# Release condition for the staged weight units in the Winograd feed-forward jobs

A Trainium2 kernel in raw Bass, reviewed for correctness before it was run.

## The reference

~~~python
import jax, jax.numpy as jnp
from jax import lax
import numpy as np
D_MODEL = 1024
BATCH = 1
SEQ = 128
DEPTH = 1
DEC_BATCH = 1
DEC_SEQ = 512
PAST_LEN = 128
GRID_W = 64
HEAD_DIM = 64
A_HEADS = 8
A_KV_HEADS = 2
A_WINDOW = 128
A_BLOCK = 128
B_HEADS = 8
NA_ROWS = 8
NA_COLS = 16
D_FF = -(-8 * D_MODEL // (3 * 256)) * 256
ROPE_BASE = 10000.0
RMS_EPS = 1e-6
NEG = -1e30
A_Q = A_HEADS * HEAD_DIM
A_KV = A_KV_HEADS * HEAD_DIM
B_W = B_HEADS * HEAD_DIM
D_IN = A_Q + 2 * A_KV + 3 * B_W + 2 * D_MODEL
SPLITS = [A_Q, A_Q + A_KV, A_Q + 2 * A_KV, A_Q + 2 * A_KV + B_W,
          A_Q + 2 * A_KV + 2 * B_W, A_Q + 2 * A_KV + 3 * B_W,
          A_Q + 2 * A_KV + 3 * B_W + D_MODEL]
kernel_name = "hybrid_dit_window_natten_prefix_step"
def rmsnorm(x, g):
    xf = x.astype(jnp.float32)
    y = xf * lax.rsqrt(jnp.mean(xf * xf, axis=-1, keepdims=True) + RMS_EPS)
    return (y * g.astype(jnp.float32)).astype(x.dtype)
def ada_mod(cvec, w_ada_l, b_ada_l):
    m = jax.nn.silu(cvec) @ w_ada_l + b_ada_l
    return jnp.split(m, 6, axis=-1)
def modulate(h, shift, scale):
    return h * (1 + scale) + shift
def rope_axis(x, pos):
    half = x.shape[-1] // 2
    inv_freq = 1.0 / (ROPE_BASE ** (jnp.arange(half, dtype=jnp.float32) / half))
    ang = pos.astype(jnp.float32)[:, None] * inv_freq[None, :]
    cos = jnp.cos(ang)[:, None, :]
    sin = jnp.sin(ang)[:, None, :]
    xf = x.astype(jnp.float32)
    x1, x2 = xf[..., :half], xf[..., half:]
    return jnp.concatenate([x1 * cos - x2 * sin, x2 * cos + x1 * sin], axis=-1).astype(x.dtype)
def rope_2d(x):
    n = x.shape[1]
    t = jnp.arange(n)
    d2 = HEAD_DIM // 2
    return jnp.concatenate([rope_axis(x[..., :d2], t // GRID_W), rope_axis(x[..., d2:], t % GRID_W)], axis=-1)
def project(h, w_in_l, qn_a, kn_a, qn_b, kn_b):
    u = h @ w_in_l
    qa, ka, va, qb, kb, vb, ga, gb = jnp.split(u, SPLITS, axis=-1)
    lead = h.shape[:-1]
    qa = rmsnorm(qa.reshape(*lead, A_HEADS, HEAD_DIM), qn_a)
    ka = rmsnorm(ka.reshape(*lead, A_KV_HEADS, HEAD_DIM), kn_a)
    va = va.reshape(*lead, A_KV_HEADS, HEAD_DIM)
    qb = rmsnorm(qb.reshape(*lead, B_HEADS, HEAD_DIM), qn_b)
    kb = rmsnorm(kb.reshape(*lead, B_HEADS, HEAD_DIM), kn_b)
    vb = vb.reshape(*lead, B_HEADS, HEAD_DIM)
    return qa, ka, va, qb, kb, vb, ga, gb
def merge_out(ya, yb, ga, gb, w_out_a_l, w_out_b_l, w_o_l):
    return (jax.nn.sigmoid(ga) * (ya @ w_out_a_l) + jax.nn.sigmoid(gb) * (yb @ w_out_b_l)) @ w_o_l
def swiglu(h, wg, wu, wd):
    return (jax.nn.silu(h @ wg) * (h @ wu)) @ wd
def ctx_attention(q, k, v, sink):
    b, l, h, d = q.shape
    kv = k.shape[2]
    g = h // kv
    m = k.shape[1]
    qg = q.reshape(b, l, kv, g, d)
    s = jnp.einsum('blkgd,bmkd->bkglm', qg, k).astype(jnp.float32) * (d ** -0.5)
    if sink is not None:
        s_sink = jnp.broadcast_to(sink.reshape(kv, g)[None, :, :, None, None].astype(jnp.float32), (b, kv, g, l, 1))
        s = jnp.concatenate([s, s_sink], axis=-1)
    p = jax.nn.softmax(s, axis=-1)[..., :m].astype(v.dtype)
    return jnp.einsum('bkglm,bmkd->blkgd', p, v).reshape(b, l, h * d)
def window_attention(q, k, v, ck, cv, sink):
    b, n, h, d = q.shape
    kv = k.shape[2]
    g = h // kv
    nb = n // A_BLOCK
    lc = ck.shape[1]
    qb = q.reshape(b, nb, A_BLOCK, kv, g, d)
    pad = ((0, 0), (A_BLOCK, A_BLOCK), (0, 0), (0, 0))
    kp = jnp.pad(k, pad).reshape(b, nb + 2, A_BLOCK, kv, d)
    vp = jnp.pad(v, pad).reshape(b, nb + 2, A_BLOCK, kv, d)
    kb = jnp.concatenate([kp[:, :nb], kp[:, 1:nb + 1], kp[:, 2:]], axis=2)
    vb = jnp.concatenate([vp[:, :nb], vp[:, 1:nb + 1], vp[:, 2:]], axis=2)
    qpos = jnp.arange(n).reshape(nb, A_BLOCK)
    kpos = (jnp.arange(nb)[:, None] - 1) * A_BLOCK + jnp.arange(3 * A_BLOCK)[None, :]
    kq = kpos[:, None, :]
    valid = (jnp.abs(qpos[:, :, None] - kq) <= A_WINDOW) & (kq >= 0) & (kq < n)
    scale = d ** -0.5
    s_loc = jnp.einsum('bnqkgd,bnskd->bnkgqs', qb, kb).astype(jnp.float32) * scale
    s_loc = jnp.where(valid[None, :, None, None], s_loc, NEG)
    s_ctx = jnp.einsum('bnqkgd,blkd->bnkgql', qb, ck).astype(jnp.float32) * scale
    s_sink = jnp.broadcast_to(sink.reshape(kv, g)[None, None, :, :, None, None].astype(jnp.float32), (b, nb, kv, g, A_BLOCK, 1))
    p = jax.nn.softmax(jnp.concatenate([s_loc, s_ctx, s_sink], axis=-1), axis=-1)
    p_loc = p[..., :3 * A_BLOCK].astype(v.dtype)
    p_ctx = p[..., 3 * A_BLOCK:3 * A_BLOCK + lc].astype(v.dtype)
    out = jnp.einsum('bnkgqs,bnskd->bnqkgd', p_loc, vb) + jnp.einsum('bnkgql,blkd->bnqkgd', p_ctx, cv)
    return out.reshape(b, n, h * d)
def neighbourhood_attention(q, k, v, ck, cv, rpb):
    b, n, h, d = q.shape
    rows_n = n // GRID_W
    wr = min(NA_ROWS, rows_n)
    s_len = wr * GRID_W
    rq = jnp.arange(rows_n)
    rs = jnp.clip(rq - wr // 2, 0, rows_n - wr)
    rows = rs[:, None] + jnp.arange(wr)[None, :]
    kg = k.reshape(b, rows_n, GRID_W, h, d)[:, rows].reshape(b, rows_n, s_len, h, d)
    vg = v.reshape(b, rows_n, GRID_W, h, d)[:, rows].reshape(b, rows_n, s_len, h, d)
    qg = q.reshape(b, rows_n, GRID_W, h, d)
    cq = jnp.arange(GRID_W)
    cs = jnp.clip(cq - NA_COLS // 2, 0, GRID_W - NA_COLS)
    kcol = jnp.arange(s_len) % GRID_W
    krow = jnp.repeat(rows, GRID_W, axis=1)
    col_valid = (kcol[None, :] >= cs[:, None]) & (kcol[None, :] < cs[:, None] + NA_COLS)
    dr = krow - rq[:, None] + (NA_ROWS - 1)
    dc = jnp.clip(kcol[None, :] - cq[:, None], -(NA_COLS - 1), NA_COLS - 1) + (NA_COLS - 1)
    bias = jnp.transpose(rpb[:, dr[:, None, :], dc[None, :, :]], (1, 0, 2, 3))
    scale = d ** -0.5
    s_loc = jnp.einsum('brqhd,brshd->brhqs', qg, kg).astype(jnp.float32) * scale + bias.astype(jnp.float32)[None]
    s_loc = jnp.where(col_valid[None, None, None], s_loc, NEG)
    s_ctx = jnp.einsum('brqhd,blhd->brhql', qg, ck).astype(jnp.float32) * scale
    p = jax.nn.softmax(jnp.concatenate([s_loc, s_ctx], axis=-1), axis=-1)
    p_loc = p[..., :s_len].astype(v.dtype)
    p_ctx = p[..., s_len:].astype(v.dtype)
    out = jnp.einsum('brhqs,brshd->brqhd', p_loc, vg) + jnp.einsum('brhql,blhd->brqhd', p_ctx, cv)
    return out.reshape(b, n, h * d)
def setup_inputs(seed: int = 0) -> dict:
    key = jax.random.key(seed)
    ks = jax.random.split(key, 26)
    f32 = jnp.float32
    nrm = lambda k, s: jax.random.normal(k, s, dtype=f32)
    return {
        "x_prompt": nrm(ks[0], (BATCH, SEQ, D_MODEL)),
        "x_sample": nrm(ks[1], (DEC_BATCH, DEC_SEQ, D_MODEL)),
        "cache_a_k": nrm(ks[2], (DEC_BATCH, DEPTH, PAST_LEN, A_KV_HEADS, HEAD_DIM)),
        "cache_a_v": nrm(ks[3], (DEC_BATCH, DEPTH, PAST_LEN, A_KV_HEADS, HEAD_DIM)),
        "cache_b_k": nrm(ks[4], (DEC_BATCH, DEPTH, PAST_LEN, B_HEADS, HEAD_DIM)),
        "cache_b_v": nrm(ks[5], (DEC_BATCH, DEPTH, PAST_LEN, B_HEADS, HEAD_DIM)),
        "c": nrm(ks[6], (DEC_BATCH, D_MODEL)),
        "c_ctx": nrm(ks[7], (D_MODEL,)),
        "w_ada": nrm(ks[8], (DEPTH, D_MODEL, 6 * D_MODEL)) * (0.5 * D_MODEL ** -0.5),
        "b_ada": nrm(ks[9], (DEPTH, 6 * D_MODEL)) * 0.02,
        "g_attn": 1.0 + 0.05 * nrm(ks[10], (DEPTH, D_MODEL)),
        "w_in": nrm(ks[11], (DEPTH, D_MODEL, D_IN)) * D_MODEL ** -0.5,
        "q_norm_a": 1.0 + 0.05 * nrm(ks[12], (DEPTH, HEAD_DIM)),
        "k_norm_a": 1.0 + 0.05 * nrm(ks[13], (DEPTH, HEAD_DIM)),
        "q_norm_b": 1.0 + 0.05 * nrm(ks[14], (DEPTH, HEAD_DIM)),
        "k_norm_b": 1.0 + 0.05 * nrm(ks[15], (DEPTH, HEAD_DIM)),
        "sink_a": nrm(ks[16], (DEPTH, A_HEADS)),
        "rpb_b": 0.1 * nrm(ks[17], (DEPTH, B_HEADS, 2 * NA_ROWS - 1, 2 * NA_COLS - 1)),
        "w_out_a": nrm(ks[18], (DEPTH, A_Q, D_MODEL)) * A_Q ** -0.5,
        "w_out_b": nrm(ks[19], (DEPTH, B_W, D_MODEL)) * B_W ** -0.5,
        "w_o": nrm(ks[20], (DEPTH, D_MODEL, D_MODEL)) * D_MODEL ** -0.5,
        "g_ffn": 1.0 + 0.05 * nrm(ks[21], (DEPTH, D_MODEL)),
        "w_gate": nrm(ks[22], (DEPTH, D_MODEL, D_FF)) * D_MODEL ** -0.5,
        "w_up": nrm(ks[23], (DEPTH, D_MODEL, D_FF)) * D_MODEL ** -0.5,
        "w_down": nrm(ks[24], (DEPTH, D_FF, D_MODEL)) * D_FF ** -0.5,
    }
def reference(x_prompt, x_sample, cache_a_k, cache_a_v, cache_b_k, cache_b_v, c, c_ctx,
              w_ada, b_ada, g_attn, w_in, q_norm_a, k_norm_a, q_norm_b, k_norm_b,
              sink_a, rpb_b, w_out_a, w_out_b, w_o, g_ffn, w_gate, w_up, w_down):
    xp = x_prompt
    xs = x_sample
    ak_list, av_list, bk_list, bv_list = [], [], [], []
    for l in range(DEPTH):
        sh1, sc1, gt1, sh2, sc2, gt2 = ada_mod(c_ctx, w_ada[l], b_ada[l])
        h = modulate(rmsnorm(xp, g_attn[l]), sh1, sc1)
        qa, ka, va, qb, kb, vb, ga, gb = project(h, w_in[l], q_norm_a[l], k_norm_a[l], q_norm_b[l], k_norm_b[l])
        ya = ctx_attention(qa, ka, va, sink_a[l])
        yb = ctx_attention(qb, kb, vb, None)
        xp = xp + gt1 * merge_out(ya, yb, ga, gb, w_out_a[l], w_out_b[l], w_o[l])
        xp = xp + gt2 * swiglu(modulate(rmsnorm(xp, g_ffn[l]), sh2, sc2), w_gate[l], w_up[l], w_down[l])
        ak_list.append(ka)
        av_list.append(va)
        bk_list.append(kb)
        bv_list.append(vb)
        sh1, sc1, gt1, sh2, sc2, gt2 = [m[:, None, :] for m in ada_mod(c, w_ada[l], b_ada[l])]
        h = modulate(rmsnorm(xs, g_attn[l]), sh1, sc1)
        qa, ka, va, qb, kb, vb, ga, gb = project(h, w_in[l], q_norm_a[l], k_norm_a[l], q_norm_b[l], k_norm_b[l])
        qa = rope_2d(qa)
        ka = rope_2d(ka)
        ya = window_attention(qa, ka, va, cache_a_k[:, l], cache_a_v[:, l], sink_a[l])
        yb = neighbourhood_attention(qb, kb, vb, cache_b_k[:, l], cache_b_v[:, l], rpb_b[l])
        xs = xs + gt1 * merge_out(ya, yb, ga, gb, w_out_a[l], w_out_b[l], w_o[l])
        xs = xs + gt2 * swiglu(modulate(rmsnorm(xs, g_ffn[l]), sh2, sc2), w_gate[l], w_up[l], w_down[l])
    new_a_k = jnp.stack(ak_list, axis=1)
    new_a_v = jnp.stack(av_list, axis=1)
    new_b_k = jnp.stack(bk_list, axis=1)
    new_b_v = jnp.stack(bv_list, axis=1)
    return (xp, xs, new_a_k, new_a_v, new_b_k, new_b_v)
_drawn_inputs = setup_inputs
def setup_inputs(seed=0):
    import zlib
    import numpy as np
    out = dict(_drawn_inputs(seed))
    spreads = {}
    factors = {'cache_a_k': 7.559,
     'cache_a_v': 6.153,
     'cache_b_k': 5.789,
     'cache_b_v': 4.335,
     'q_norm_a': 8.0,
     'q_norm_b': 8.0,
     'sink_a': 64.0,
     'rpb_b': 8.0,
     'g_ffn': 3.932}
    for name, (base, spread) in spreads.items():
        noise = np.random.default_rng([zlib.crc32(name.encode()), seed]).standard_normal(out[name].shape)
        drawn = base * np.exp(spread * noise) if base else spread * noise
        out[name] = __import__('jax').numpy.asarray(drawn.astype(out[name].dtype))
    for name, factor in factors.items():
        out[name] = (out[name] * factor).astype(out[name].dtype)
    return out
~~~

## The kernel before

This version failed with a data race:

~~~text
RaceCondition: Single-core race (core 0)
READ(stage) without proper synchronization with prior op WRITE(stage) that updates stage_in1 to 256, but this READ only waited on stage_in1 >= 240. The prior op is SDMA packets on HWDGE queue of SP (qSPDynamicHW) engines 0,1,2,3,4,5,6,7,8,9,10,11,12,13,14,15 (#144 on engine 0).
Prior Instruction I-311 :  SP DMACopy wait:S[lo_S2]>=1 out=[dt.float32@stage_set+1024:[[4096, 128], [1, 1024]]] in=[dt.float32@w_main_set+7995392:[[1024, 128], [1, 1024]]] queue=qSPDynamicHW mode=Copy oob_is_err=True cce_op=AluOpType.bypass single_packet=False ant_dge_precooked=True  update:S[stage_in1]+=16
Current Instruction I-1983 : ACT Activation wait:S[pe_unit]>=56 out=[dt.float32r@w_hi_set+3072:[[4096, 128], [1, 512]]] in=[dt.float32@stage_set+1536:[[4096, 128], [1, 512]], 0, 1, 0] func=ActivationFunctionType.Copy  update:S[hi_A22]++1
~~~

Parts that the change does not touch are left out, as marked.

~~~python
import numpy as np
import concourse.bass as bass
from concourse import mybir
from contextlib import ExitStack, contextmanager
P = 128
D_MODEL, D_FF = 1024, 2816
CTX, LAT = 128, 512
T = CTX + LAT
TH = T // 2
KT = D_MODEL // P
GRID_W, HD = 64, 64
ROWS = LAT // GRID_W
A_HEADS, B_HEADS = 8, 8
NA_ROWS, NA_COLS = 8, 16
NEG = -1e30
BIG = 3.0e38
RMS_EPS = 1e-6
SCALE = HD ** -0.5
B_COL0 = [0, 8, 24, 40]
B_NCOL = [24, 32, 32, 24]
RING = 4
N_QKV = 18
U_GATE = N_QKV
N_GATE = 8
N_GATE_ATT = 7
U_OUT = U_GATE + N_GATE
U_MERGE = U_OUT + 4
U_WO = U_MERGE + 12
U_FFN = U_WO + KT
FF_PARTS = [8, 8, 6]
N_UNITS = U_FFN + sum(2 * f + KT for f in FF_PARTS)
SHIFT1, SCALE1, GATE1, SHIFT2, SCALE2, GATE2 = range(6)
N_STD = 3
LEFT = ("A11", "S1", "A12", "S4", "S2", "S3", "A22")
LEFT_AT = {"A11": (0, 0), "A12": (0, 512), "S2": (1, 0), "S1": (1, 512), "S3": (2, 0), "S4": (2, 512), "A22": (3, 0)}
BANK_OF = {"A11": 4, "S1": 5, "A12": 6, "S4": 7, "S2": 0, "S3": 1, "A22": 2}
FF_FIRST = [sum(FF_PARTS[:part]) for part in range(len(FF_PARTS))]
JOBS = []
# ... lines 39 to 41 left out
JOB_UNIT = U_FFN + 2 * N_STD
# ... lines 43 to 61 left out
def order_of(j):
    return ("A11", "S1", "A12") + (("S4", "S2") if starts_down(j) else ("S2", "S4")) + ("S3", "A22")
def jobs_before(part):
    return sum(p < part for p, _, _ in JOBS)
# ... lines 66 to 70 left out
V_BADA, V_GATTN, V_GFFN, V_GAIN, V_SINK, N_VEC = 0, 48, 56, 64, 68, 76
C_IDENT, C_HEADS, C_ONE, C_SEL, C_COS, C_SIN, C_MASK, N_CONST = 0, 128, 130, 131, 133, 645, 1157, 1669
ADA_GRP, ADA_N = 4, 2 * P
QA, KA, QB, KB = 0, 4, 5, 9
N_QK = 13
B_QA, B_KV, B_QB, B_KB, B_VB = range(5)
BLOCKS = [(0, 4, 512), (4, 2, 256), (6, 4, 512), (10, 4, 512), (14, 4, 512)]
N_ACC = 5 * len(BLOCKS)
BANKS = [3, 0, 1, 2, 5, 4, 6, 7]
def acc_bank(b, i):
    return BANKS[(5 * b + i) % 8]
TR_QA, TR_KA, TR_QB, TR_KB, N_TR = 0, 5, 7, 12, 17
TURN_QA, TURN_QB, TURN_KB = [1, 2, 7, 3, 0], [5, 4, 6, 5, 4], [0, 1, 2, 0, 1]
ST_QA, ST_KA, ST_QB, ST_KB, N_STAT = 0, 40, 50, 90, 130
# ... lines 85 to 101 left out
def hybrid_dit_program(nc, x_t, c_t, w_ada1, w_ada, w_main, vecs, consts, cache_ka,
                       cache_va, cache_kb, cache_vb, rpb, y_t, new_ka, new_va, new_kb, new_vb):
    F32, F32R = mybir.dt.float32, mybir.dt.float32r
    ALU, ACT = mybir.AluOpType, mybir.ActivationFunctionType
    ds = bass.ds
    ctx = ExitStack()
    with ctx:
        def sb(name, shape, dt=F32, scope=ctx):
            return scope.enter_context(nc.sbuf_tensor(name, shape, dt))
        def sem(name):
            return ctx.enter_context(nc.semaphore(name))
# ... lines 113 to 156 left out
        H_U = H_C21
# ... lines 158 to 184 left out
            vf_flat = vf[:, :, :].rearrange("p a t -> p (a t)")
            tq = [vf_flat[:, i * 512:(i + 1) * 512] for i in range(5)]
            tka = vf_flat[:, 2560:3200]
            qk_flat = qk[:, :, :].rearrange("p a t -> p (a t)")
            cbc_late = [qk_flat[:, 0:1024], cossin[:, :]]
            late_unit = [qk_flat[:, 1024:2048], vf_flat[:, 1920:2944]]
            junk_late = qk_flat[:, 2048:3072]
            ada1_st = ([qk[:, :, :].rearrange("p a t -> p (a t)")[:, i * 2048:(i + 1) * 2048] for i in range(4)]
                       + [vf[:, :, :].rearrange("p a t -> p (a t)")[:, 0:2048]])
        with ExitStack() as s2:
            sb("x_place", [P, KT * T], scope=s2)
            y_hi = sb("y_hi", [P, KT, T], F32R, scope=s2)
            y_lo = sb("y_lo", [P, KT, T], F32R, scope=s2)
            m_hi = sb("m_hi", [P, KT, T], F32R, scope=s2)
            m_lo = sb("m_lo", [P, KT, T], F32R, scope=s2)
            s3_second = sb("s3_second", [P, 512], scope=s2)
            t_hi, t_lo = (m[:, :, :].rearrange("p k (h t) -> p (k h) t", h=2) for m in (m_hi, m_lo))
        with ExitStack() as s3:
            y23_hi, y23_lo = sb("y23_hi", [P, 4, T], F32R, scope=s3), sb("y23_lo", [P, 4, T], F32R, scope=s3)
            sb("y_hi_first", [P, 2, T], scope=s3)
            b1, t1_sb = sb("b1", [P, 4, T], scope=s3), sb("t1_sb", [P, 4, TH], scope=s3)
            sb("y_lo_first", [P, 2, T], scope=s3)
            b2, t2_sb = sb("b2", [P, 4, T], scope=s3), sb("t2_sb", [P, 4, TH], scope=s3)
            h_full = [(b1 if k < 4 else b2)[:, k % 4, :] for k in range(KT)]
        ps = ctx.enter_context(nc.psum_tensor("ps", [P, 8, 512], F32))
        ident, heads1, one1 = cst[:, C_IDENT:C_IDENT + P], cst[:, C_HEADS:C_HEADS + 2], cst[:, C_ONE:C_ONE + 1]
        sel = cst[:, C_SEL:C_SEL + 2]
        def slot_ps(s):
            return ps[:, 2 * s:2 * s + 2, 0:TH]
        def halves(tile):
            return tile.rearrange("p (a b) -> p a b", a=2)
        consts_in = sem("consts_in")
        c_in, cst_in = sem("c_in"), sem("cst_in")
        x_in = [sem(f"x_in{i}") for i in range(KT)]
        cache_in = sem("cache_in")
        stage_in = [sem(f"stage_in{i}") for i in range(RING)]
        bias_in = [sem(f"bias_in{i}") for i in range(4)]
        ada1_in = [sem(f"ada1_in{i}") for i in range(ADA1_SLOTS)]
        ada2_in = [sem(f"ada2_in{i}") for i in range(ADA2_SLOTS + 2)]
        xr_in = sem("xr_in")
        out_kv = sem("out_kv")
        out_y = sem("out_y")
        eps_set = sem("eps_set")
        c_tanh = sem("c_tanh")
        c_ready = sem("c_ready")
        cpad_zero, cbc_copied = sem("cpad_zero"), sem("cbc_copied")
        ada_pe, ada_copied, ada_t = sem("ada_pe"), sem("ada_copied"), sem("ada_t")
        ada_dve = sem("ada_dve")
        mod1 = sem("mod1")
        mod2 = sem("mod2")
        sq_done = sem("sq_done")
        sum_done = sem("sum_done")
        x1_done, sum2_done, wo_half = sem("x1_done"), sem("sum2_done"), sem("wo_half")
        rms_ss, rms_sqrt, rms_rec, rms_bc, rbc_done = (sem(n) for n in
                                                       ("rms_ss", "rms_sqrt", "rms_rec", "rms_bc", "rbc_done"))
        xn_done, h32_done, hhi_done, h_ready = (sem(n) for n in ("xn_done", "h32_done", "hhi_done", "h_ready"))
        hi_done, lo_done, pe_unit = sem("hi_done"), sem("lo_done"), sem("pe_unit")
        act_read = sem("act_read")
        dve_read = sem("dve_read")
        acc_done, qsq_done, ss_done, stat_sqrt, qn_done = (sem(n) for n in ("acc_done", "qsq_done", "ss_done", "stat_sqrt", "qn_done"))
        tr_done, tr_used, stat_ready = sem("tr_done"), sem("tr_used"), sem("stat_ready")
        cbc_moved = sem("cbc_moved")
        v_out, v_in = sem("v_out"), sem("v_in")
        v_grid = nc.dram_tensor("v_grid", [LAT, 512], F32, kind="Internal").ap()
        rope_done = sem("rope_done")
        bb_zero = sem("bb_zero")
        score_done, ttr_done, exp_done, norm_done, t_done, pt_done, pv_done, o_done = (
            sem(n) for n in ("score_done", "ttr_done", "exp_done", "norm_done", "t_done", "pt_done", "pv_done", "o_done"))
        yhi_done, y_ready = sem("yhi_done"), sem("y_ready")
        cbc_ready, m32_done, mhi_done, m_ready = (sem(n) for n in ("cbc_ready", "m32_done", "mhi_done", "m_ready"))
        tanh_done, a32_done, ahi_done, a_ready = (sem(n) for n in ("tanh_done", "a32_done", "ahi_done", "a_ready"))
        x_out = sem("x_out")
        r_done, r_out = sem("r_done"), [sem(f"r_out{i}") for i in range(4)]
        y1_sum, y1_hi, y1_lo, y23_sum, y23_hi_done, y23_lo_done, y4_sum, y4_hi, y4_lo = (
            sem(n) for n in ("y1_sum", "y1_hi", "y1_lo", "y23_sum", "y23_hi_done", "y23_lo_done", "y4_sum", "y4_hi", "y4_lo"))
        left_hi, left_lo, left_used = ({op: sem(f"{kind}_{op}") for op in LEFT} for kind in ("hi", "lo", "used"))
        s1_sum, s2_sum, s3_sum, s4_sum = (sem(f"s{i}_sum") for i in (1, 2, 3, 4))
        s3_in = sem("s3_in")
        s1_own, s2_own, s3_own, s4_own = (sem(f"s{i}_own") for i in (1, 2, 3, 4))
        t_sum, t_hi_done, t_ready = sem("t_sum"), sem("t_hi_done"), sem("t_ready")
        p1_copied, gate_used, c11_done, v_done, c22_done, c12_done, c21_done = (
            sem(n) for n in ("p1_copied", "gate_used", "c11_done", "v_done", "c22_done", "c12_done", "c21_done"))
        dve_own = sem("dve_own")
        PAIRS = [(mixer, t, blk) for mixer in "AB" for t in range(4) for blk in range(5)]
        N_PAIRS = len(PAIRS)
        FIRST_B = N_PAIRS // 2
        def score_parts(mixer, t, blk, hh):
            r = slice(hh * HD, (hh + 1) * HD)
            if mixer == "A":
                k = qk[r, KA, :]
                if blk == 0:
                    return [(384, k[:, 0:CTX])]
                n = blk - 1
                keys = [k[:, CTX + 128 * (n - 1):CTX + 128 * n]] if n else []
                keys += [cka[r, :], k[:, CTX + 128 * n:CTX + 128 * min(n + 2, 4)]]
                at, parts = 512 - sum(x.shape[1] for x in keys), []
                for x in keys:
                    parts.append((at, x))
                    at += x.shape[1]
                return parts
            k = qk[r, KB + t, :]
            if blk == 0:
                return [(0, k[:, 0:CTX])]
            c0, n = B_COL0[blk - 1] * ROWS, B_NCOL[blk - 1] * ROWS
            return [(0, ckb[r, t, :]), (128, k[:, CTX + c0:CTX + c0 + n])]
        def columns(mixer, t, blk):
            parts = score_parts(mixer, t, blk, 0)
            return parts[0][0], parts[-1][0] + parts[-1][1].shape[1]
        def value_parts(mixer, t, blk, hh):
            lo = columns(mixer, t, blk)[0]
            if mixer == "A":
                c = slice(hh * HD, (hh + 1) * HD)
                if blk == 0:
                    return [(lo, P, va[:, 0, c])]
                n = blk - 1
                tiles = ([va[:, n, c]] if n else []) + [cva[:, c], va[:, n + 1, c]]
                tiles += [va[:, n + 2, c]] if n < 3 else []
                return [(lo + P * i, P, v) for i, v in enumerate(tiles)]
            c = slice(t * P + hh * HD, t * P + (hh + 1) * HD)
            if blk == 0:
                return [(0, P, vb[:, 0, c])]
            ctxp = [(0, P, cvb[:, c])]
            if blk == 1:
                return ctxp + [(192, P, vb[:, 1, c]), (128, 64, vbh[:, 0, c])]
            if blk == 4:
                return ctxp + [(128, P, vb[:, 3, c]), (256, 64, vbh[:, 1, c])]
            return ctxp + [(128, P, vb[:, blk - 1, c]), (256, P, vb[:, blk, c])]
        GATE_FIRST = 3
        GATE_STEPS, due = [], 0
        for p in range(N_PAIRS):
            due += N_GATE_ATT * KT - GATE_FIRST
            GATE_STEPS.append([])
            while due >= N_PAIRS and GATE_FIRST + sum(map(len, GATE_STEPS)) < N_GATE_ATT * KT:
                step = divmod(GATE_FIRST + sum(map(len, GATE_STEPS)), KT)
                if step[1] == 0 and GATE_STEPS[-1]:
                    break
                GATE_STEPS[-1].append(step)
                due -= N_PAIRS
        def gate_steps(p):
            return GATE_STEPS[p]
        SPLIT_HI_LATER, SPLIT_LO_LATER = 1, 2
        def ada2_sum(p):
            n = p - 1 if p < FIRST_B else p - FIRST_B - 1 + 2 * ADA2_A
            if p in (0, FIRST_B) or (p < FIRST_B and n >= 2 * ADA2_A) or n >= 2 * (N_ADA2 - ADA2_QKV):
                return None
            return ADA2_QKV + n // 2, n % 2
        ADA2_LATE = ADA2_QKV + ADA2_A
        def ada2_slot(a):
            return a % ADA2_SLOTS if a < ADA2_QKV else 3 + a % 2 if a < ADA2_LATE else ADA2_SLOTS + (a - ADA2_LATE) % 2
        def ada2_unit(a):
            if a >= ADA2_LATE:
                return late_unit[(a - ADA2_LATE) % 2]
            return x[:, ada2_slot(a) * 1024:(ada2_slot(a) + 1) * 1024]
        def ada2_arrived(a):
            return 16 * sum(ada2_slot(b) == ada2_slot(a) for b in range(a + 1))
        def gate_ended(p):
            return next((g for g, k in gate_steps(p) if k == KT - 1), None) if p >= 0 else None
        def grid_cols(tile):
            return tile[:, CTX:T].rearrange("p (c r) -> p r c", r=ROWS)
        def ada_bank(k):
            return 6 + k % 2 if k >= 2 else 2 + k
        X_BY_SP, X_BY_ACT = (0, 2, 4, 5, 6, 7), (1, 3)
        def load_x(eng, k):
            eng.dma_start(x[:, k * T:(k + 1) * T], x_t[:, k, :]).then_inc(x_in[k], 16)
        def left_stage(op, j):
            n = job_half(j) * P
            if op == "S3":
                return (s3_sb, s3_second)[j % 2][:, 0:n]
            slot = (JOB_UNIT + 2 * j + (op in ("S1", "A22"))) % RING
            at = n if op in ("A12", "S4", "A22") else 0
            return stage[:, slot, at:at + n]
        def left_place(op, j):
            slot, at = LEFT_AT[op]
            return slot, at + (j % 2 * 512 if op == "A22" else 0)
        def sum_made(op, j):
            n = sum_number(j)
            if sums_by_vector(j):
                return {"S1": s1_own, "S2": s2_own, "S3": s3_own, "S4": s4_own}[op], n
            return {"S1": s1_sum, "S2": s2_sum, "S3": s3_sum, "S4": s4_sum}[op], 16 * n
        def unit_arrived(u):
            return stage_in[u % RING], 16 * (u // RING + 1)
        def unit_used(u):
            if u < JOB_UNIT:
                return lo_done, u + 1
            j, second = divmod(u - JOB_UNIT, 2)
            return left_lo["S2" if second else "S4"], j + 1
        def slot_free(op, j):
            if op == "A22" and j == 1 or j == 0:
                return pe_unit, U_FFN + {0: 3, 1: 4, 2: 5, 3: 6}[LEFT_AT[op][0]]
            return left_used[op], j - 1 if op == "A22" else j
        block = ctx.enter_context(nc.Block())
        @block.sync
        def _(sp):
            def load_unit(u, slot):
                sp.dma_start(stage[:, slot, :], w_main[u, :, :]).then_inc(stage_in[slot], 16)
            UNIT_AFTER_ADA = {2: 1, 3: 2, 5: 3}
            def load_ada1(k):
                if k >= ADA1_SLOTS:
                    sp.wait_ge(ada_pe, k - ADA1_SLOTS + 1)
                sp.dma_start(ada1_st[k % ADA1_SLOTS], w_ada1[k, :, :]).then_inc(ada1_in[k % ADA1_SLOTS], 16)
            for k in X_BY_SP:
                load_x(sp, k)
            load_ada1(0)
            load_unit(0, 0)
            for k in range(1, KT):
                load_ada1(k)
                if k in (2, 3, 5):
                    load_unit(UNIT_AFTER_ADA[k], UNIT_AFTER_ADA[k])
                if k == ADA1_SLOTS:
                    for dst, src in ((cossin[:, :], consts[:, C_COS:C_COS + 2 * LAT]), (amask[:, :], consts[:, C_MASK:C_MASK + 512]), (cka[:, :], cache_ka), (cva[:, :], cache_va),
                                     (ckb[:, :, :], cache_kb), (cvb[:, :], cache_vb)):
                        sp.dma_start(dst, src).then_inc(cache_in, 16)
            for u in range(RING, 2 * RING):
                sp.wait_ge(lo_done, u - RING + 1)
                load_unit(u, u % RING)
            def load_ada2(a):
                if a < ADA2_SLOTS:
                    sp.wait_ge(xn_done, KT)
                else:
                    sp.wait_ge(ada_dve, a - ADA2_SLOTS + 1 if a < ADA2_QKV else a - 1)
                if a == ADA2_LATE:
                    sp.wait_ge(score_done, 2 * FIRST_B)
                sp.dma_start(ada2_unit(a), w_ada[a, :, :]).then_inc(ada2_in[ada2_slot(a)], 16)
            def load_next(u):
                sp.wait_ge(lo_done, u - RING + 1)
                load_unit(u, u % RING)
            loaded = 0
            for u in range(N_QKV):
                load_next(u + 2 * RING)
                while loaded < min(sum(ADA2_OF[:u]) + ADA2_SLOTS, ADA2_QKV):
                    load_ada2(loaded)
                    loaded += 1
            load_ada2(loaded)
            load_ada2(loaded + 1)
            sp.wait_ge(tr_used, TR_KA + 2)
            sp.dma_start(new_ka, qk[:, KA, 0:CTX]).then_inc(out_kv, 16)
            sp.wait_ge(tr_used, TR_KB + 1)
            sp.dma_start(new_kb, qk[:, KB:KB + 4, 0:CTX]).then_inc(out_kv, 16)
            sp.wait_ge(act_read, 5 * B_VB + 1)
            sp.dma_start(new_va, va[:, 0, :]).then_inc(out_kv, 16)
            sp.dma_start(new_vb, vb[:, 0, :]).then_inc(out_kv, 16)
            by_col = v_grid.rearrange("(c r) d -> r c d", r=ROWS)
            for r in range(ROWS):
                if r % 2 == 0:
                    sp.wait_ge(act_read, 5 * B_VB + 2 + r // 2)
                sp.dma_start(by_col[r], vst[r % 2 * GRID_W:(r % 2 + 1) * GRID_W, r // 2, :]).then_inc(v_out, 16)
            edge = 8 * ROWS
            sp.wait_ge(v_out, 16 * ROWS)
            sp.dma_start(vb[:, 1:4, :], v_grid[edge:LAT - edge, :].rearrange("(n p) d -> p n d", p=P)).then_inc(v_in, 16)
            sp.dma_start(vbh[:, 0, :], v_grid[0:edge, :]).then_inc(v_in, 16)
            sp.dma_start(vbh[:, 1, :], v_grid[LAT - edge:LAT, :]).then_inc(v_in, 16)
            def load_bias(t, j):
                sp.dma_start(bb[:, j, :, 128:384], rpb[t, j, :, :, :]).then_inc(bias_in[j], 16)
            for p in range(N_PAIRS):
                if p == 2 * ADA2_A:
                    sp.wait_ge(bb_zero, 1)
                    for j in range(4):
                        load_bias(0, j)
                mixer, t, blk = PAIRS[p]
                if mixer == "B" and blk and t < 3:
                    sp.wait_ge(ttr_done, 2 * p + 2)
                    load_bias(t + 1, blk - 1)
                if p == FIRST_B - 2:
                    load_ada2(ADA2_LATE)
                    load_ada2(ADA2_LATE + 1)
                if ada2_sum(p) and ada2_sum(p)[1] and ada2_sum(p)[0] + 2 < (ADA2_LATE if p < FIRST_B else N_ADA2):
                    load_ada2(ada2_sum(p)[0] + 2)
                g = gate_ended(p - SPLIT_LO_LATER)
                if g is not None:
                    load_next(U_GATE + g + 2 * RING)
            late = sum(gate_ended(p) is not None for p in range(N_PAIRS - SPLIT_LO_LATER, N_PAIRS))
            for u in range(U_GATE + N_GATE_ATT - late + 2 * RING, U_WO):
                load_next(u)
            sp.wait_ge(y_ready, KT)
            sp.dma_start(x[:, :], x_t.rearrange("p k t -> p (k t)")).then_inc(xr_in, 16)
            for u in range(U_WO, JOB_UNIT):
                sp.wait_ge(*unit_used(u - RING))
                load_unit(u, u % RING)
            for j in range(len(JOBS)):
                for u in (JOB_UNIT + 2 * j + 1, JOB_UNIT + 2 * j):
                    sp.wait_ge(*unit_used(u - RING))
                    load_unit(u, u % RING)
            sp.wait_ge(out_kv, 64)
            sp.wait_ge(x_out, 16)
            for i in range(4):
                sp.wait_ge(r_out[i], 16 * 2 * len(FF_PARTS))
        @block.gpsimd
        def _(pool):
            nc.gpsimd.memset(cpad[:, :, :], 0.0).then_inc(cpad_zero, 1)
            nc.gpsimd.memset(eps, RMS_EPS).then_inc(eps_set, 1)
            pool.wait_ge(score_done, 2 * 10)
            pool.wait_ge(rope_done, 5)
            for v in range(2):
                ins = nc.gpsimd.tensor_copy(cbc_late[v], cbc[:, v * D_MODEL:(v + 1) * D_MODEL])
            ins.then_inc(cbc_moved, 1)
            pool.wait_ge(x1_done, 8)
            pool.dma_start(y_t.rearrange("p k t -> p (k t)"), x[:, :]).then_inc(x_out, 16)
            def s1(j):
                u, n = JOB_UNIT + 2 * j, job_half(j) * P
                pool.wait_ge(*unit_arrived(u + 1))
                pool.dma_start(left_stage("S1", j), w_main[u + 1, :, n:2 * n], accum_op=ALU.add).then_inc(s1_sum, 16)
            def s3_first(j):
                if j >= 2:
                    pool.wait_ge(left_lo["S3"], j - 1)
                pool.dma_start(left_stage("S3", j), w_main[JOB_UNIT + 2 * j, :, 0:job_half(j) * P]).then_inc(s3_in, 16)
            def s3_second_term(j):
                pool.wait_ge(s3_in, 16 * sum_number(j))
                pool.dma_start(left_stage("S3", j), w_main[JOB_UNIT + 2 * j + 1, :, 0:job_half(j) * P],
                               accum_op=ALU.add).then_inc(s3_sum, 16)
            def s2(j):
                pool.wait_ge(*sum_made("S1", j))
                pool.wait_ge(left_lo["A11"], j + 1)
                pool.dma_start(left_stage("S2", j), left_stage("S1", j), accum_op=ALU.add).then_inc(s2_sum, 16)
            def s4(j):
                pool.wait_ge(*sum_made("S2", j))
                pool.wait_ge(left_lo["A12"], j + 1)
                pool.dma_start(left_stage("S4", j), left_stage("S2", j), accum_op=ALU.add).then_inc(s4_sum, 16)
            def by_transfers(j):
                return j < len(JOBS) and not sums_by_vector(j)
            def add_result(j, second):
                d, n = down_number(j), JOBS[j][2] + second
                i = d % 2 * 2 + second
                pool.wait_ge(r_done, 2 * d + second + 1)
                pool.wait_ge(x_out, 16)
                if d >= 2:
                    pool.wait_ge(r_out[i], 16 * (d // 2))
                pool.dma_start(y_t[:, n, :], kept[i], accum_op=ALU.add).then_inc(r_out[i], 16)
            s1(0)
            s3_first(0)
            s2(0)
            s3_second_term(0)
            s4(0)
            s1(1)
            s3_first(1)
            s3_second_term(1)
            for j in range(len(JOBS)):
                if j and JOBS[j - 1][1] is None:
                    add_result(j - 1, 1)
                if by_transfers(j + 1):
                    s2(j + 1)
                if by_transfers(j + 2):
                    s3_first(j + 2)
                    s1(j + 2)
                if by_transfers(j + 1):
                    s4(j + 1)
                if by_transfers(j + 2):
                    s3_second_term(j + 2)
                if JOBS[j][1] is None:
                    add_result(j, 0)
            add_result(len(JOBS) - 1, 1)
        @block.scalar
        def _(act):
            def split_hi(u, slot):
                use = (u - slot) * (16 // RING) + 16
                act.wait_ge(stage_in[slot], use)
                act.activation(w_hi[:, slot, :], stage[:, slot, :], ACT.Copy).then_inc(hi_done, 1)
            def h_tile(n, k, norm, cols):
                act.wait_ge(xn_done, n + 1)
                if n % KT >= 2:
                    act.wait_ge(h_ready, n - 1)
                shift = (SHIFT1, SHIFT2)[norm] * KT
                for kind, part in ((0, slice(0, CTX)), (1, slice(max(cols.start, CTX), cols.stop))):
                    if norm and not kind:
                        continue
                    g, s = (norm * KT + k) * 2 + kind, (shift + k) * 2 + kind
                    h32 = h_full[k] if norm else h32_first[k % 2]
                    ins = act.activation(h32[:, part], xn[k % 2][:, part], ACT.Identity,
                                         bias=mod[:, s:s + 1], scale=gain[:, g:g + 1])
                ins.then_inc(h32_done, 1)
                act.wait_ge(h32_done, n + 1)
                act.activation(h_hi[:, k, cols], h32[:, cols], ACT.Copy).then_inc(hhi_done, 1)
# ... lines 556 to 820 left out
            def y_high(f):
                i, half = tile_of(f)
                act.wait_ge(a32_done, f + 1)
                if part_of(f):
                    act.wait_ge(left_used["A22"], jobs_before(part_of(f)))
                end = TH if i < half else T
                act.activation(y_hi[:, i, 0:end], product_of(f)[:, 0:end], ACT.Copy).then_inc(ahi_done, 1)
# ... lines 828 to 844 left out
            def left_high(op, j):
                if op in ("A11", "A12"):
                    act.wait_ge(*unit_arrived(JOB_UNIT + 2 * j))
                elif op == "A22":
                    act.wait_ge(*unit_arrived(JOB_UNIT + 2 * j + 1))
                else:
# ... lines 851 to 861 left out
            def half_tanh(j, half):
# ... lines 863 to 868 left out
                if half:
                    ins.then_inc(tanh_done, 1)
            def scaled(j, second):
                d, n = down_number(j), JOBS[j][2] + second
                i = d % 2 * 2 + second
                act.wait_ge(c21_done if second else c12_done, j + 1)
                if d >= 2:
                    act.wait_ge(r_out[i], 16 * (d // 2))
                g = (GATE2 * KT + n) * 2
                for kind, t in ((0, slice(0, CTX)), (1, slice(CTX, T))):
                    ins = act.activation(kept[i][:, t], (low_sb if second else high_sb)[:, t], ACT.Identity,
                                         scale=mod[:, g + kind:g + kind + 1])
                ins.then_inc(r_done, 1)
# ... lines 882 to 894 left out
            left_high("S1", 0)
            left_high("S2", 0)
            gate_tanh(2)
            y_sums_high(1)
            left_high("A22", 0)
            left_high("S3", 0)
            for j in range(len(JOBS)):
# ... lines 902 to 907 left out
                if more:
                    left_high("A11", j + 1)
                left_high("S4", j)
                copy_p1(j)
                if ended is not None:
                    y_sums_high(ended)
                if more:
                    left_high("S1", j + 1)
                    left_high("A22", j + 1)
                    left_high("A12", j + 1)
                if f is not None:
                    half_tanh(j, 0)
                if more:
                    left_high("S2", j + 1)
                if f is not None:
                    half_tanh(j, 1)
# ... lines 924 to 929 left out
        def _(dve):
# ... lines 931 to 1300 left out
            def left_low(op, j):
# ... lines 1302 to 1304 left out
                dve.tensor_tensor(w_lo[:, slot, w], left_stage(op, j), w_hi[:, slot, w].bitcast(F32),
                                  ALU.subtract).then_inc(left_lo[op], 1)
            def s3(j):
                dve.wait_ge(*unit_arrived(JOB_UNIT + 2 * j))
                dve.wait_ge(*unit_arrived(JOB_UNIT + 2 * j + 1))
                dve.wait_ge(left_lo["S3"], j - 1)
                dve.tensor_tensor(left_stage("S3", j), left_stage("A11", j), left_stage("S1", j), ALU.add).then_inc(s3_own, 1)
            def s1(j):
                dve.wait_ge(*sum_made("S3", j))
                dve.tensor_tensor(left_stage("S1", j), left_stage("S1", j), left_stage("A22", j), ALU.add).then_inc(s1_own, 1)
            def s2(j):
                dve.wait_ge(*sum_made("S1", j))
                dve.wait_ge(left_lo["A11"], j + 1)
                dve.tensor_tensor(left_stage("S2", j), left_stage("A11", j), left_stage("S1", j), ALU.add).then_inc(s2_own, 1)
            def s4(j):
                dve.wait_ge(*sum_made("S2", j))
                dve.wait_ge(left_lo["A12"], j + 1)
                dve.tensor_tensor(left_stage("S4", j), left_stage("A12", j), left_stage("S2", j), ALU.add).then_inc(s4_own, 1)
            def of_product(op):
                return ps[:, BANK_OF[op], 0:TH]
# ... lines 1325 to 1328 left out
            def u2_v_c12(j):
                dve.wait_ge(left_used["S2"], j + 1)
                own.mark(dve.tensor_tensor(by_half[:, H_U, :], of_product("S2"), by_half[:, H_P1, :], ALU.subtract))
                own.wait()
                dve.tensor_tensor(by_half[:, H_V, :], of_product("S1"), by_half[:, H_U, :], ALU.add).then_inc(v_done, 1)
                dve.wait_ge(v_done, j + 1)
                dve.tensor_tensor(by_half[:, H_C12, :], of_product("S4"), by_half[:, H_V, :], ALU.subtract).then_inc(c12_done, 1)
            def c22_u3(j):
                dve.wait_ge(left_used["S3"], j + 1)
# ... lines 1338 to 1341 left out
            def c21(j):
                dve.wait_ge(left_used["A22"], j + 1)
                dve.wait_ge(c22_done, j + 1)
                dve.tensor_tensor(by_half[:, H_C21, :], of_product("A22"), by_half[:, H_U, :], ALU.add).then_inc(c21_done, 1)
            def gate_times(j):
                dve.wait_ge(tanh_done, JOBS[j][1] + 1)
# ... lines 1348 to 1376 left out
            left_low("S1", 0)
            left_low("S2", 0)
            gated(2)
            y_sums_low(1)
            left_low("A22", 0)
            for j in range(len(JOBS)):
                f, more = JOBS[j][1], j + 1 < len(JOBS)
# ... lines 1384 to 1395 left out
                if more:
                    left_low("A11", j + 1)
                left_low("S4", j)
                if own_sums:
                    s2(j + 1)
# ... lines 1401 to 1404 left out
                if more:
                    left_low("S1", j + 1)
                    left_low("A22", j + 1)
                    left_low("A12", j + 1)
                if own_sums:
                    s4(j + 1)
                u2_v_c12(j)
                if more:
                    left_low("S2", j + 1)
                c22_u3(j)
                if f is not None:
# ... lines 1416 to 1418 left out
        def _(pe):
# ... lines 1420 to 1716 left out
            def right(op, part, j, k):
                half = job_half(j)
                if JOBS[j][1] is not None:
                    if op in ("A11", "A12", "S4"):
                        t = slice(TH, T) if op == "S4" else slice(0, TH)
                        return (h_hi, h_lo)[part][:, k + (0 if op == "A11" else half), t]
                    return (t_hi, t_lo)[part][:, 4 * ("S1", "S2", "S3", "A22").index(op) + k, :]
                if op in ("A11", "S1"):
                    return (y_hi, y_lo)[part][:, k, slice(0, TH) if op == "A11" else slice(TH, T)]
                if op in ("A12", "S4"):
                    return (y_hi, y_lo)[part][:, half + k, slice(0, TH) if op == "A12" else slice(TH, T)]
                if op in ("S2", "S3"):
                    return (y23_hi, y23_lo)[part][:, k, slice(0, TH) if op == "S2" else slice(TH, T)]
                return (h_hi, h_lo)[part][:, k, TH:T]
            def right_made(op, j, k):
                first, half = FF_FIRST[JOBS[j][0]], job_half(j)
                f = first + k + (half if op in ("A12", "S4") else 0)
                if op in ("A11", "A12", "S4"):
                    return a_ready, f + 1
                return {"S1": y1_lo, "S2": y23_lo_done, "S3": y23_lo_done, "A22": y4_lo}[op], pair_of(f) + 1
            def product(op, j):
                pe.wait_ge(left_lo[op], j + 1)
                if j == 0 and op not in ("A11", "A12", "S4"):
                    pe.wait_ge(t_ready, ("S1", "S2", "S3", "A22").index(op) + 1)
                slot, at = left_place(op, j)
                half = job_half(j)
# ... lines 1743 to 1750 left out
            for j in range(len(JOBS)):
                if j == 0:
                    free = dict(A11=(a32_done, 2), S1=(a32_done, 2), A12=(a32_done, 2), S4=(a32_done, 2),
                                S2=(gate_used, 3), S3=(gate_used, 3), A22=(a32_done, 3))
                else:
                    free = dict(A11=(p1_copied, j), S1=(v_done, j), A12=(c11_done, j), S4=(c12_done, j),
                                S2=(v_done, j), S3=(c22_done, j), A22=(c21_done, j))
                for op in order_of(j):
                    pe.wait_ge(*free[op])
# ... lines 1760 to 1823 left out
def kernel(x_prompt, x_sample, cache_a_k, cache_a_v, cache_b_k, cache_b_v, c, c_ctx, w_ada, b_ada, g_attn, w_in,
# ... lines 1825 to 1856 left out
    for name, v in arrays.items():
        arrays[name] = v = np.ascontiguousarray(v)
        args.append(nc.dram_tensor(name, v.shape, mybir.dt.from_np(v.dtype), kind="ExternalInput").ap())
    for name, shape in outs.items():
        args.append(nc.dram_tensor(name, shape, mybir.dt.from_np(f), kind="ExternalOutput").ap())
# ... lines 1862 to 1869 left out
~~~

## The change

The feed-forward jobs stream weight units through a four-slot `stage` ring. The sync engine may reload a slot only after the last operand derived from its old unit has been split into high and low parts. In the first job the split of A22 comes after the split of S2, so the second unit of job 0 is now released by the A22 low part. Later jobs split A22 before S2 and keep the S2 release.

~~~diff
--- before.py
+++ after.py
@@ -366,9 +366,9 @@
         def unit_used(u):
             if u < JOB_UNIT:
                 return lo_done, u + 1
             j, second = divmod(u - JOB_UNIT, 2)
-            return left_lo["S2" if second else "S4"], j + 1
+            return left_lo["S4" if not second else "S2" if j else "A22"], j + 1
         def slot_free(op, j):
             if op == "A22" and j == 1 or j == 0:
                 return pe_unit, U_FFN + {0: 3, 1: 4, 2: 5, 3: 6}[LEFT_AT[op][0]]
             return left_used[op], j - 1 if op == "A22" else j
~~~

## The check

The check is the build for the chip, then a run in the instruction-level simulator with its race detector on. The run must end, and the outputs must be finite and agree with the reference within bounds. The ways it can end:

A. it passes
B. a data race: two accesses to the same memory (SBUF, PSUM or DRAM) that nothing orders, a PSUM bank conflict among them
C. a semaphore race: a wait that different increments can meet, or an increment or clear that is not ordered with a wait and can change what the wait sees
D. deadlock or hang: instructions wait on each other for ever, whether the build finds the cycle, the simulator stops, or the run times out
E. NaN or inf turns up in an output or on the way
F. wrong values: finite, but they differ from the reference by more than the check allows
G. a read of memory that was never written or still holds another tile's data, or an access out of bounds
H. the build refuses the kernel: no space, an operand or instruction that the hardware rules do not allow, or a check of the builder such as low-precision accumulation
I. the chip stops the program with an error

## The review, before the run

**The reported race.** `JOB_UNIT` is 56, so unit 57 is job 0's second unit, in slot 1. It is reloaded by unit 61 of job 2. ACT and DVE prepare S1(0), S2(0), then A22(0), so `lo_S2 >= 1` did not cover the A22 read.

The new condition is `lo_A22 >= 1`. The A22 low part reads the stage and `w_hi`, so it should follow the A22 high part (the wait lies in lines left out). On DVE it follows the S1 and S2 low parts. The S2 sum transfer, which reads the S1 half of the slot, finishes before the S2 split. Every reader of unit 57 is covered.

**Later jobs.** For j >= 1 both engines run S1, A22, A12, S2. `lo_S2 >= j + 1` therefore still follows A22(j). The first unit is released by S4, after A11, A12 and S2. Safe.

**Counts.** `lo_A22` rises once per job and the new wait is for 1. Unit 61 raises `stage_in1` from 240 to 256, and only after A22(0) consumed 240. No mixed increments.

**Deadlock.** A22(0) waits for `pe_unit >= 56`, the end of the standard units, and needs no job 2 load. SP waits in turn for `lo_A22 >= 1`, `lo_S4 >= 1`, `lo_S2 >= 2`, `lo_S4 >= 2`. Each comes from an earlier trip than the one that needs the load. Pool's `s1(2)` now waits for a somewhat later unit 61, but A22(0) is in the DVE preamble. No cycle found.

**Operand places.** A22 alternates between columns 0 and 512 of slot 3. `slot_free` asks for `left_used["A22"] >= j - 1`, or `pe_unit >= 56` for j of 0 and 1. S3 alternates two tiles behind `left_lo["S3"]`. Safe.

**Least trusted: the product reads after the point where the old run stopped.** PE follows `order_of(j)`:

`(("S4", "S2") if starts_down(j) else ("S2", "S4"))`

A job that does not start a down projection therefore runs A11, S1, A12, S2, S4, S3, A22. DVE's `u2_v_c12(j)` opens with `dve.wait_ge(left_used["S2"], j + 1)`. It makes U2 from S2 and V from S1, then waits only on its own `v_done` before:

`dve.tensor_tensor(by_half[:, H_C12, :], of_product("S4"), by_half[:, H_V, :], ALU.subtract)`

With S4 before S2, the S2 wait would cover the S4 product. With S2 first it does not, because PE signals S2(j) and only then runs S4(j) into bank 7.

Looking for a transitive cover on job 0:
- DVE's S4(0) low part precedes PE's S4(0), so it is the wrong direction.
- Preparing A11(1), S1(1) and A12(1) needs `left_used` of A11, S1 and A12 at 1, all before S2 in PE order.
- A22(1) needs only `pe_unit`.
- S4(0)'s own `slot_free` concerns the previous user of its place.
- `left_used["S3"] >= 1`, which would imply S4(0), is first awaited in `c22_u3`, after C12.

No shown line waits on `left_used["S4"]` at j + 1. PE protects only the reverse direction, through `S4=(c12_done, j)`. C12 can read bank 7 before or during PE's S4 matmuls. The Trainium skill's PSUM page also says that a TensorE write and a VectorE read on one bank and quadrant at once are a collision. Even if the values land in time, the detector has no edge between write and read. The old run died in the preamble at A22(0), before the first C12, so it says nothing about this place.

**Other checks.** The vector sums chain S3, S1, S2, S4 through their semaphores, with A11 and A12 low parts awaited before the in-place writes. The change touches no shape, dtype or numeric path. A generic wait in the lines left out could still close the S4 gap.

Chances: A 0.19, B 0.71, C 0.02, D 0.03, E 0.01, F 0.02, G 0.01, H 0.005, I 0.005.

Forecast: B

## The result

The version failed with a data race.

~~~text
PsumBankConflict: PSUM bank conflict (core 0): DVE READ(ps) and the earlier PE WRITE(ps) both use PSUM bank 7, partitions 0-31, and nothing orders them: the earlier instruction is PE instruction #3283 and engine DVE is only synchronized with PE instructions through #3271. Two engines may not access one 2048-byte PSUM bank within the same 32-partition quadrant at the same time, reads included and whether or not their bytes overlap (here partitions 0-127 on PE and 0-127 on DVE): the bank is one single-ported RAM per partition and the hardware does not arbitrate. On trn2 the NEFF runs to completion and NRT reports TRAINIUM_NC_ERROR_TYPE_PSUM_COLLISION (NRT_EXEC_COMPLETED_WITH_ERR, code 1004), a colliding read can return corrupted data and a colliding Activation or DVE write is mostly dropped; measured for every pairing of a PE write, an Activation read or write and a DVE read or write in one block, clean across quadrants and across banks. Order the two with a semaphore wait, or put them on different banks. (neuron-cc's scheduler fences such pairs, in a pass concourse does not run; Tile serializes the accesses to each PSUM bank.)
Prior Instruction I-9227 :  PE Matmult out=[dt.float32@ps_set+3584:[[4096, 128], [1, 320]]] in=[dt.float32r@h_hi_set+4800:[[5120, 128], [1, 320]], dt.float32r@w_lo_set+2944:[[4096, 128], [1, 128]]] start_tensor_calc=False stop_tensor_calc=True tile_size=(128, 128) tile_position=(0, 0)  update:S[used_S4]++1
Current Instruction I-4167 : DVE TensorTensor wait:S[v_done]>=1 out=[dt.float32@scr_set+1600:[[6400, 128], [1, 320]]] in=[dt.float32@ps_set+3584:[[4096, 128], [1, 320]], dt.float32@scr_set+3200:[[6400, 128], [1, 320]]] op=AluOpType.subtract  update:S[c12_done]++1
~~~

## The repair

A later version passed the same check. Against the failing version:

~~~diff
--- before.py
+++ after.py
@@ -1325,18 +1325,19 @@
             def c11(j):
                 dve.wait_ge(left_used["A12"], j + 1)
                 dve.wait_ge(p1_copied, j + 1)
                 dve.tensor_tensor(by_half[:, H_C11, :], of_product("A12"), by_half[:, H_P1, :], ALU.add).then_inc(c11_done, 1)
             def u2_v_c12(j):
                 dve.wait_ge(left_used["S2"], j + 1)
                 own.mark(dve.tensor_tensor(by_half[:, H_U, :], of_product("S2"), by_half[:, H_P1, :], ALU.subtract))
                 own.wait()
                 dve.tensor_tensor(by_half[:, H_V, :], of_product("S1"), by_half[:, H_U, :], ALU.add).then_inc(v_done, 1)
+                dve.wait_ge(left_used["S4"], j + 1)
                 dve.wait_ge(v_done, j + 1)
                 dve.tensor_tensor(by_half[:, H_C12, :], of_product("S4"), by_half[:, H_V, :], ALU.subtract).then_inc(c12_done, 1)
             def c22_u3(j):
                 dve.wait_ge(left_used["S3"], j + 1)
                 dve.wait_ge(v_done, j + 1)
                 dve.tensor_tensor(two(H_U, H_C22), two(H_U, H_V),
                                   ps[:, BANK_OF["S3"]:BANK_OF["S3"] + 1, 0:TH].to_broadcast([P, 2, TH]),
                                   ALU.subtract).then_inc(c22_done, 1)
             def c21(j):
~~~

## Why

**The fault.** It lies in `u2_v_c12(j)` on DVE and is older than the change. The function opens with `dve.wait_ge(left_used["S2"], j + 1)`. It forms U2 from the S2 product and V from the S1 product. It then waits on `v_done`, which DVE itself increments, and runs:

`dve.tensor_tensor(by_half[:, H_C12, :], of_product("S4"), by_half[:, H_V, :], ALU.subtract)`

In the failing version no line shown makes DVE wait on `left_used["S4"]` at j + 1 before that read. The S2 wait covers S4 only where PE runs S4 first. `order_of(j)` gives `("S4", "S2") if starts_down(j) else ("S2", "S4")`, so in the second order `used_S2` rises before PE has finished S4.

**The message.** The DVE instruction waits for `S[v_done]>=1` and updates `c12_done`, so it is C12 of job 0. It reads `ps_set+3584`, and 3584 = 7 * 512, which is bank 7 as in `BANK_OF["S4"]`.

The PE instruction writes the same place and updates `S[used_S4]`. Its weights start at `w_lo_set+2944` = 2 * 1024 + 512 + 3 * 128. That is the place of S4, `(2, 512)`, at k = 3. Its right operand starts at 4800 = 7 * 640 + 320, which is `h_hi[:, 7, TH:T]`, or k + half with half = 4. With `stop_tensor_calc=True` it is the last matmul of S4.

DVE is synchronized with PE through #3271, and the write is #3283, twelve instructions later. Four k steps in three high and low passes make twelve, so #3271 fits the last matmul of S2, with all of S4 behind it. The pass count and `starts_down` are in lines left out, so this is an inference.

The wait `S4=(c12_done, j)` on PE orders only the other direction: the next job's S4 write after this job's C12 read.

**Why it showed only now.** The earlier run stopped at the read of A22's half of `stage` slot 1. That race came from unit 61 being loaded once `lo_S2` reached 1. The `unit_used` change moved that release to `lo_A22`, and the run went on to C12. The change touches no line that orders PE's S4 against DVE.

**The repair.** Its single added line is `dve.wait_ge(left_used["S4"], j + 1)`, placed before C12. The increment of `used_S4` is attached to the last S4 matmul, so reaching j + 1 means that the matmul has finished. The line adds the missing order and does not merely quiet the check. In jobs that run S4 before S2 the S2 wait already implies it.

It adds no cycle. On DVE, `left_low("S4", j)` stands before `u2_v_c12(j)`, and PE's S4 of job j needs `c12_done` only up to j, which is the previous job's C12. The later version passed the whole check. The diff against the failing version leaves `unit_used` alone, so the A22 release stays in the passing code and the `stage` race did not return.

**Not settled.** The run reports the PE write as the earlier of the two, so it does not show a wrong value being read. How close the two accesses came in time is not shown. No run of the passing version with the old `unit_used` is shown.

## On a chip

It could do harm on a chip: the code lets C12 read bank 7 before S4 has finished, which gives a partial or old sum. If the accesses overlap, the Trainium skill's PSUM page reports from measurements on trn2 that a TensorE write against a VectorE read in one bank and quadrant raises a collision error and that colliding reads mostly return wrong data. Whether this kernel's timing makes them overlap is not shown.

## The review in hindsight

The review was right in both the letter and the place. The deciding step was to look past the changed function to the code that the old run had never reached, and to read DVE's waits against PE's issue order: "With S2 first it does not, because PE signals S2(j) and only then runs S4(j) into bank 7."

It then tested whether some other wait could cover S4 indirectly. It went through A11(1), S1(1), A12(1) and A22(1), and found that the first wait implying S4, `left_used["S3"]`, comes only in `c22_u3`, after C12. The message confirms the pair: PE's last S4 matmul against the C12 subtraction of job 0. The wait that the review found missing, `left_used["S4"]` at j + 1, is the line that the repair adds.

The runs do not contradict its account of the changed release: the passing version keeps that line.

## What to carry to other kernels

When one race is fixed, check the code after the point where the earlier run stopped, because that run says nothing about it. Where the producer's order depends on a condition, as in `order_of(j)`, check the consumer's waits under each order: a wait on one product covers another only if the producer always issues that other first. A wait on the consumer's own semaphore, such as `v_done` here, adds no order against the engine that fills the PSUM bank beyond what the consumer had already waited for, and a wait by the producer on the consumer protects only the writes that come after that wait.
